# Gated hybrid of dilated-window and latent attention with input and output projections

A Trainium2 kernel in Tile, and a series of changes to it. Each change is traced through the code, then its result is given.

The first phase walks `seq`, two halves of eleven weight groups, and projects 128-row blocks on the PE; results leave PSUM through ScalarE and VectorE and are parked in DRAM tiles by `store` and `flush`. The windowed branch then runs 64 units, eight per head: scores go into `S` tiles, row maxima of three windows are combined by the `m_fwd` and `m_back` steps, and exponentials are turned by `a_trans` and multiplied by V in `p_pv` one unit later. `tail(g)` spreads the finish of head g (denominators, gate, store) over the units that follow it. The latent branch works in chunks of 512 queries through `b_s`, `b_t`, `b_pv` and `b_close`, and the `o_` functions apply the output projection. Tiles of one name share `bufs` slots, and semaphores follow from the tracked reads and writes of each tile.

## The inputs

The reference program's inputs, by name, type and shape:

~~~text
x: float32 [1, 2048, 1024]
positions: int32 [1, 2048]
rel_bias: float32 [32, 8]
norm_gain: float32 [1, 1024]
w_in: float32 [1, 1024, 2976]
a_q_gain: float32 [1, 64]
a_k_gain: float32 [1, 64]
q_c_gain: float32 [1, 256]
w_uq: float32 [1, 256, 768]
kv_c_gain: float32 [1, 128]
w_ukv: float32 [1, 128, 1024]
qn_gain: float32 [1, 64]
qr_gain: float32 [1, 32]
kn_gain: float32 [1, 64]
kr_gain: float32 [1, 32]
w_out: float32 [1, 1024, 1024]
~~~

## The kernel

This version passes the check below. Parts that the changes do not touch are left out, as marked.

~~~python
from contextlib import ExitStack
import numpy as np
import concourse.bass as bass
import concourse.tile as tile
from concourse import mybir
from concourse._compat import with_exitstack
import concourse._compat as _compat
def _warn_once_fixed(msg, *args, **kwargs):
    kwargs.pop("level", None)
    pass
_compat.warn_once_per_call_stack = _warn_once_fixed
_compat.log.warn_once_per_call_stack = _warn_once_fixed
try:
    import concourse.bass as _b
    _b.log.warn_once_per_call_stack = _warn_once_fixed
except Exception:
    pass
F32 = mybir.dt.float32
F32R = mybir.dt.float32r
I32 = mybir.dt.int32
AF = mybir.ActivationFunctionType
OP = mybir.AluOpType
AX = mybir.AxisListType
S = 2048
D = 1024
NB = 16
EPS = 1e-6
NEG = -1e30
TWO_PI_PARTS = (6.28125, 0.00193023681640625, 5.066394805908203e-06, 3.958120942115784e-09,
                1.0231815394945443e-11)
NP = 21
LEAD = 8
LEAD1 = 8
FIRST = 12
ZST = 2
EVD = 1
PVD = 1
LAG = 18
B3 = (1,)
LDS = 3
EXA = 2
ZC = 10
SIDE0 = 24
CUT7 = 15
EARLY = ((0, 0), (0, 2))
SLEAD = 5
XLEAD = 1
QT = (4, 6, 12, 16)
LATE = ((6, 3), (7, 0), (7, 1), (7, 2), (7, 3))
NPT = 5
NPA = 6
WPL = (1,)
MXB = 10
EVA = (0, 0, 0, 1)
EVB = (0, 1)
SCALE_B = 96.0 ** -0.5
QA0, KA0, VA0, ZA0, CQ0, CKV0, KR0, ZB0 = 0, 512, 1024, 1536, 2048, 2304, 2432, 2464
class Pipe:
    def __init__(self):
        self.live = []
    def add(self, stages):
        self.live.append(list(stages))
# ... lines 63 to 69 left out
def weave(a, b):
    n, m = len(a), len(b)
    i = j = 0
    while i < n or j < m:
        if j >= m or (i < n and i * m <= j * n):
            a[i]()
            i += 1
        else:
            b[j]()
            j += 1
def f32(ap):
    return ap.bitcast(F32)
@with_exitstack
def hybrid_kernel(ctx: ExitStack, tc: tile.TileContext, x, positions, rel_bias, norm_gain, w_in,
# ... lines 84 to 87 left out
    PSUM = bass.MemoryType.PSUM
    DRAM = bass.MemoryType.DRAM
# ... lines 90 to 95 left out
    cp = ctx.enter_context(tc.tile_pool(name="consts", bufs=1))
    dr = ctx.enter_context(tc.tile_pool(name="dram", bufs=1, space=DRAM))
    qT = dr.tile([2, 4, 128, S], F32, name="qT")
    kT = dr.tile([2, 4, 128, S], F32, name="kT")
    qN = dr.tile([8, 64, S], F32, name="qN")
    qR = dr.tile([8, 32, S], F32, name="qR")
    kN = dr.tile([8, 64, S], F32, name="kN")
    kR = dr.tile([32, S], F32, name="kR")
    vA = dr.tile([S, 512], F32, name="vA")
    vA2 = dr.tile([S, 512], F32, name="vA2")
    vA3 = dr.tile([S, 512], F32, name="vA3")
    vB = dr.tile([8, S, 64], F32, name="vB")
    GD = [dr.tile([128, S], F32, name=f"GD{i}") for i in range(8)]
    mixD = [dr.tile([64, S], F32, name=f"mixD{i}") for i in range(16)]
    BV = dr.tile([3, 8, 512], F32, name="BV")
    rD = [dr.tile([16, 128], F32, name=f"rD{i}") for i in range(16)]
    biasD = dr.tile([8, 128, 640], F32, name="biasD")
    CM = cp.tile([128, 528], F32, name="CM")
# ... lines 114 to 118 left out
    CNT = CM[:, 248:251]
    mhalf = CM[:, 252:272]
    L32, L32b = CM[:, 272:400], CM[:, 400:528]
    def rstd_pow(dst, src, n):
        pool.tensor_tensor(dst, src, mhalf[:, 0:n], op=OP.pow)
    def bcast_rows(ap, n):
        return bass.AP(tensor=ap.tensor, offset=ap.offset, ap=[[0, 128], [1, n]])
    ST = {n: ExitStack() for n in ("p1", "pz", "ps1", "psz", "pp", "pas", "px", "pa2", "pb0", "pb2", "po1", "po2", "pss", "pso", "psx")}
    def pool_of(n, side, space=None):
        kw = dict(space=space) if space else {}
        return ST[n].enter_context(tc.tile_pool(name=n, bufs=1, side=side, reuse_waits="tile", **kw))
    PZ = pool_of("pz", "right")
# ... lines 131 to 133 left out
    def xtile(shape, dt=F32):
        return P1.tile(shape, dt, name="xt", tag="xt", bufs=3)
    mm_n = [0]
    def mm_tile():
        mm_n[0] += 1
        if mm_n[0] % 3:
            return psZ.tile([128, 512], F32, name="mz", bufs=2)
        return psA.tile([128, 512], F32, name="mm", bufs=1)
    def tp_tile():
        return psA.tile([128, 4, 128], F32, name="tp", bufs=3)
    deferred = []
    ends = []
    def store(dst, src):
        deferred.append((clock[0] + 1, dst, src))
    def flush(always=False):
        while deferred and (always or deferred[0][0] <= clock[0]):
            _, dst, src = deferred.pop(0)
            act.dma_start(dst, src)
    clock = [0]
    ng = cp.tile([128, 8], F32, name="ng")
    hTh, hTl = {}, {}
    XT, RST = {}, {}
    def x_load(b):
        XT[b] = xtile([128, D])
        sp.dma_start(XT[b], xv[b])
    def junk_tile():
        return P1.tile([128, 512], mybir.dt.bfloat16, name="junk", bufs=1)
    def h0(b):
        st = P1.tile([128, 4], F32, name="hst", bufs=3)
        for u in range(2):
            act.activation(junk_tile(), XT[b][:, 512 * u:512 * u + 512], AF.Square, accum_out=st[:, 2 * u:2 * u + 1])
        dve.tensor_tensor(st[:, 1:2], st[:, 0:1], st[:, 2:3], op=OP.add)
        dve.tensor_scalar(st[:, 1:2], st[:, 1:2], 1.0 / D, EPS, op0=OP.mult, op1=OP.add)
        rstd_pow(st[:, 2:3], st[:, 1:2], 1)
        RST[b] = st
    def h1(b):
        dve.tensor_scalar(XT[b], XT[b], RST[b][:, 2:3], None, op0=OP.mult)
    def h2(b):
        c, o = divmod(b, 4)
        if o == 0:
            hTh[c] = PZ.tile([128, 8, 512], F32R, name="hTh", bufs=2)
            hTl[c] = PZ.tile([128, 8, 512], F32R, name="hTl", bufs=2)
        for u in range(2):
            tp = tp_tile()
            for t in range(4):
                k = 4 * u + t
                pe.transpose(tp[:, t, :], XT[b][:, k * 128:(k + 1) * 128], ident)
            dh = hTh[c][:, 4 * u:4 * u + 4, o * 128:(o + 1) * 128]
            dl = hTl[c][:, 4 * u:4 * u + 4, o * 128:(o + 1) * 128]
            act.activation(dh, tp, AF.Copy)
            dve.tensor_sub(dl, tp, f32(dh))
    WH, WL = {}, {}
# ... lines 186 to 189 left out
    G = {"g0": (CQ0, 256, VA0, 64), "g1": (CKV0, 160, VA0 + 64, 128), "g2": (VA0 + 192, 320, 0, 0)}
# ... lines 191 to 195 left out
    ORDER = ("g0 g1 q0 z0 q1 z1 k0 z2 k1 g2 z3".split(), "g0 g1 q0 q1 k0 k1 g2 z0 z1 z2 z3".split())
    seq = [(h, n) for h in range(2) for n in ORDER[h]]
    WRAW = {}
    def w_load(n):
# ... lines 200 to 203 left out
        r = WRAW[n] = PZ.tile([128, 2, 320], F32, name="wraw", bufs=2)
        s = slice(2 * u, 2 * u + 2)
        sp.dma_start(r[:, :, :n0], w_in[:, s, c0:c0 + n0])
        if n1:
            sp.dma_start(r[:, :, n0:n0 + n1], w_in[:, s, c1:c1 + n1])
    def w_split(n):
# ... lines 210 to 213 left out
        if u == 0:
            WH[key] = PZ.tile([128, 8, 320], F32R, name="wh", bufs=2)
            WL[key] = PZ.tile([128, 8, 320], F32R, name="wl", bufs=2)
        w = G[key[1]][1] + G[key[1]][3]
        r = WRAW.pop(n)
        for j in range(2):
            k = 2 * u + j
# ... lines 221 to 235 left out
    pos_i = P1.tile([NB, 128], I32, name="pos_i")
    sp.dma_start(pos_i, positions.rearrange("o (b p) -> (o b) p", p=128))
    invf = P1.tile([128, 16], F32, name="invf")
    sp.dma_start(invf, bcast_rows(cinv, 16))
    gains = {}
    for nm, ap, n in (("qr", qr_gain, 32), ("kr", kr_gain, 32)):
        gains[nm] = P1.tile([128, n], F32, name="g_" + nm)
        sp.dma_start(gains[nm], bcast_rows(ap, n))
    ugain = P1.tile([128, 3], F32, name="ugain")
    sp.dma_start(ugain[:, 0:2], q_c_gain.rearrange("o (k p) -> p (o k)", p=128))
    sp.dma_start(ugain[:, 2:3], kv_c_gain.rearrange("o (k p) -> p (o k)", p=128))
    gcol = P1.tile([128, 6], F32, name="gcol")
    dve.memset(gcol, 1.0)
    for i, ap in enumerate((a_q_gain, a_k_gain, qn_gain, kn_gain)):
        src = bass.AP(tensor=ap.tensor, offset=ap.offset, ap=[[1, 64], [1, 1]])
        sp.dma_start(gcol[0:64, i:i + 1], src)
        sp.dma_start(gcol[64:128, i:i + 1], src)
# ... lines 253 to 256 left out
    dve.scalar_tensor_tensor(gcol[:, 4:5], gcol[:, 0:1], 0.125, gcol[:, 1:2], op0=OP.mult, op1=OP.mult)
    dve.tensor_mul(gcol[:, 5:6], gcol[:, 2:3], gcol[:, 3:4])
    gAcol = gcol[:, 4:5]
    gBcol = gcol[:, 5:6]
    tabs = {}
    def rope_tables():
        a = xtile([128, 4, NB, 16])
        ti = xtile([128, NB, 16], I32)
        pf = P1.tile([128, NB], F32, name="pf")
        pt = P1.tile([NB, 128], F32, name="pt")
        dve.tensor_copy(pt.rearrange("b (r a) -> b r a", r=16), pos_i.rearrange("b (a r) -> b r a", r=16))
        tp = tp_tile()[:, 0, :NB]
        pe.transpose(tp, pt, ident[0:NB, 0:NB])
        dve.tensor_copy(pf, tp)
        ang, t1, t2, t3 = (a[:, i] for i in range(4))
        dve.tensor_tensor(ang, pf[:, :, None].to_broadcast([128, NB, 16]),
                          invf[:, None, :].to_broadcast([128, NB, 16]), op=OP.mult)
        dve.tensor_scalar(ti, ang, 0.15915494309189535, None, op0=OP.mult)
        dve.tensor_copy(t1, ti)
        for part in TWO_PI_PARTS:
            dve.scalar_tensor_tensor(ang, t1, -part, ang, op0=OP.mult, op1=OP.add)
        for cmp_op, lim, add in ((OP.is_gt, 3.1415927410125732, -6.283185307179586),
                                 (OP.is_lt, -3.1415927410125732, 6.283185307179586)):
            dve.tensor_scalar(t1, ang, lim, add, op0=cmp_op, op1=OP.mult)
            dve.tensor_add(ang, ang, t1)
        dve.tensor_scalar(ang, ang, 3.1415925, -3.1415925, op0=OP.min, op1=OP.max)
        for nm in "cs":
            tabs[nm] = P1.tile([128, NB, 16], F32, name="tab_" + nm)
        act.activation(tabs["s"], ang, AF.Sin)
        act.activation(t2, ang, AF.Sin, scale=0.5)
        dve.tensor_mul(t3, t2, t2)
        dve.tensor_scalar(tabs["c"], t3, -2.0, 1.0, op0=OP.mult, op1=OP.add)
    uqh = P1.tile([128, 2, 768], F32R, name="uqh")
    uql = P1.tile([128, 2, 768], F32R, name="uql")
    ukh = P1.tile([128, 1024], F32R, name="ukh")
    ukl = P1.tile([128, 1024], F32R, name="ukl")
    def up_weights(u):
        if u < 2:
            hi, lo, src = uqh[:, u, :], uql[:, u, :], w_uq[:, u, :]
        else:
            hi, lo, src = ukh, ukl, w_ukv
        r = xtile([128, D])[:, :src.shape[1]]
        sp.dma_start(r, src)
        g = ugain[:, u:u + 1]
        act.activation(hi, r, AF.Copy, scale=g)
        dve.scalar_tensor_tensor(lo, r, g, f32(hi), op0=OP.mult, op1=OP.subtract)
    relm = P1.tile([33, 8], F32, name="relm")
# ... lines 304 to 306 left out
    OH = {}
# ... lines 308 to 310 left out
    def bias_mm(i):
# ... lines 312 to 314 left out
        act.activation(st, p[0:8, :], AF.Copy)
        store(BV[i], st)
    def bias_rows(i, u=0):
        n = 256 if i < 2 else 128
        bv, bd = BV[:], biasD[:]
        for row, step, num, back, off in ((((u, 8, 16, 1, 16 * u),),
                                           tuple((32 * b + u, 8, 4, 1, 32 * b + 4 * u) for b in range(4)),
                                           ((0, 1, 128, 1, 0),))[i]):
            sp.dma_start(bass.AP(tensor=bd.tensor, offset=bd.offset + 256 * i + 640 * row,
                                 ap=[[81920, 8], [640 * step, num], [1, n]]),
                         bass.AP(tensor=bv.tensor, offset=bv.offset + 4096 * i + 127 - off,
                                 ap=[[512, 8], [-back, num], [1, n]]))
    cT = P1.tile([128, 8, 3, 128], F32, name="cT")
    krr = P1.tile([128, 8, 32], F32, name="krr")
    PS = {}
# ... lines 330 to 337 left out
    def v_hi(nh, src):
        v = P1.tile([128, 5, 64], F32, name="vst", bufs=2)[:, :nh]
        act.activation(v, src.rearrange("p (h d) -> p h d", d=64), AF.Copy)
        return v
    def v_lo(v, b, h0_):
        n = v.shape[1]
        store(vA[128 * b:128 * b + 128, 64 * h0_:64 * (h0_ + n)], v.rearrange("p h d -> p (h d)"))
    def v_turn(n):
        a, a2, a3 = vA[:], vA2[:], vA3[:]
        o = 512 * 512 * n
        sp.dma_start(bass.AP(tensor=a2.tensor, offset=a2.offset + o, ap=[[65536, 4], [4096, 16], [1, 4096]]),
                     bass.AP(tensor=a.tensor, offset=a.offset + o, ap=[[4096, 4], [16384, 16], [1, 4096]]))
        sp.dma_start(bass.AP(tensor=a3.tensor, offset=a3.offset + 16384 * n, ap=[[65536, 16], [4096, 4], [1, 4096]]),
                     bass.AP(tensor=a.tensor, offset=a.offset + o, ap=[[4096, 16], [65536, 4], [1, 4096]]))
    def qraw_tile():
        return P1.tile([128, 256], F32, name="qraw", bufs=5)
    def unit_g0(key, b):
        st = {}
        def s1():
            ps = PS[key, b]
            m = st["m"] = P1.tile([128, 4], F32, name="cst", bufs=3)
            raw = st["raw"] = qraw_tile()
            act.activation(raw, ps[:, :256], AF.Copy)
            st["v"] = v_hi(1, ps[:, 256:320])
            act.activation(junk_tile()[:, :256], raw, AF.Square, accum_out=m[:, 0:1])
        def s2():
            m = st["m"]
            v_lo(st["v"], b, 0)
            dve.tensor_scalar(m[:, 1:2], m[:, 0:1], 1.0 / 256, EPS, op0=OP.mult, op1=OP.add)
            rstd_pow(m[:, 2:3], m[:, 1:2], 1)
        def s3():
            dve.tensor_scalar(st["raw"], st["raw"], st["m"][:, 2:3], None, op0=OP.mult)
        def s4():
            tp = tp_tile()
            for i in range(2):
                pe.transpose(tp[:, i, :], st["raw"][:, i * 128:(i + 1) * 128], ident)
            act.activation(cT[:, b % 8, 0:2, :], tp[:, 0:2, :], AF.Copy)
        return [lambda: mm_tok(key, 320, b), s1, s2, s3, s4]
    def unit_g1(key, b):
        st = {}
        def s1():
            ps = PS[key, b]
            m = st["m"] = P1.tile([128, 8], F32, name="cst1", bufs=3)
# ... lines 381 to 391 left out
        def s3():
            raw, m = st["raw"], st["m"]
            dve.tensor_scalar(raw[:, :128], raw[:, :128], m[:, 4:5], None, op0=OP.mult)
            kr = raw[:, 128:160]
            dve.scalar_tensor_tensor(kr, kr, m[:, 5:6], gains["kr"], op0=OP.mult, op1=OP.mult)
            for i, nm in enumerate("cs"):
# ... lines 398 to 412 left out
    def unit_qk(key, b, p0, isq):
        st = {}
        def s1():
            raw = st["raw"] = qraw_tile().rearrange("p (h d) -> p h d", d=64)
            sq = st["sq"] = P1.tile([128, 4, 64], F32, name="sq", bufs=2)
            act.activation(raw, PS[key, b][:, :256].rearrange("p (h d) -> p h d", d=64), AF.Copy)
            act.activation(sq, raw, AF.Square)
        def s2():
            m = st["m"] = P1.tile([128, 12], F32, name="qst", bufs=3)
# ... lines 422 to 426 left out
        def s4():
# ... lines 428 to 432 left out
            t = P1.tile([128, 2, 2, 128], F32R, name="qst_", bufs=2)
# ... lines 434 to 446 left out
    def unit_z(key, j, c, row):
        st = {}
        def s0():
            ps = st["ps"] = mm_tile() if P1 is not None else psZ.tile([128, 512], F32, name="mz", bufs=2)
# ... lines 451 to 453 left out
        def s1():
            t = PZ.tile([128, 512], F32, name="zst", bufs=ZST)
# ... lines 456 to 459 left out
    def post(b, kind):
# ... lines 461 to 464 left out
        def split_c():
            ks = slice(0, 2) if isq else slice(2, 3)
            ch = st["ch"] = P1.tile([128, 2, 128], F32R, name="ch", bufs=1)[:, :ks.stop - ks.start]
            cl = st["cl"] = P1.tile([128, 2, 128], F32R, name="cl", bufs=1)[:, :ks.stop - ks.start]
# ... lines 469 to 472 left out
        def up():
            p = st["p"] = [psA.tile([128, 512], F32, name="up", bufs=2) for _ in range(2)]
# ... lines 475 to 483 left out
        def evac():
            st["r"] = P1.tile([128, 1024], F32, name="praw", bufs=3)
# ... lines 486 to 488 left out
        def norm():
            r = st["r"]
            sw = 96 if isq else 64
            sq = st["sq"] = P1.tile([128, 8, 96], F32, name="psq", bufs=1)
            act.activation(sq[:, :, :sw], r[:, :, :sw], AF.Square)
        def norm2():
            sq = st["sq"]
            m = st["m"] = P1.tile([128, 48], F32, name="pst", bufs=2)
# ... lines 497 to 506 left out
        def scale():
            r, m = st["r"], st["m"]
            n = st["n"] = P1.tile([128, 8, 64], F32, name="pn", bufs=2)
# ... lines 510 to 515 left out
        def rope():
            r = st["r"]
            qr = P1.tile([128, 2, 8, 32], F32, name="qrp", bufs=1)
            o = st["o"] = P1.tile([128, 8, 32], F32, name="po_", bufs=1)
# ... lines 520 to 525 left out
        def turned(src, n):
# ... lines 527 to 529 left out
            return tp[:, :n, :], P1.tile([128, 4, 128], F32, name="sg", bufs=2)[:, :n, :]
# ... lines 531 to 565 left out
    RATE = (0.32, 0.4)
    SPLIT8 = ((), (0,), (), (1,), (), (2,), (), (3,))
    SPLIT4 = ((), (0,), (1, 2), (3,))
    late = []
    for gi, (half, nm) in enumerate(seq):
        key = (half, nm)
        units = []
        if nm[0] == "z":
            zi = int(nm[1])
            for c in (2 * half, 2 * half + 1):
                for j in range(2):
                    units.append(unit_z(key, j, c, 2 * zi + j))
        else:
            for b in range(8 * half, 8 * half + 8):
                if nm == "g0":
                    units.append(unit_g0(key, b))
                elif nm == "g1":
                    units.append(unit_g1(key, b))
                elif nm == "g2":
                    units.append(unit_g2(key, b))
                else:
                    units.append(unit_qk(key, b, 2 * int(nm[1]), nm[0] == "q"))
        nu = len(units)
        for i, unit in enumerate(units):
            if half == 1 and nm[0] == "z" and not (todo_bg or bg.live):
                late.append((gi, i, nu, unit))
                continue
            if nm == "g0" and half == 0:
                if i + 3 < 8:
                    x_load(i + 3)
                if i + 2 < 8:
                    h0(i + 2)
            if nm == "g0" and half == 1:
                b = 12 + i
                if i < 1:
# ... lines 601 to 606 left out
            clock[0] += 1
            flush()
            main.add(unit)
            main.tick()
            if nm == "g0" and half == 0 and i + 1 < 8:
                h1(i + 1)
                h2(i + 1)
            for u in (SPLIT8 if nu == 8 else SPLIT4)[i]:
                w_split(4 * gi + 4 + u)
            if half == 0 and gi == 9 and i == 5:
                for b in range(8, 11):
                    x_load(b)
            if half == 0 and gi == 9 and i in (6, 7):
                h0(2 + i)
            if half == 0 and gi == 10:
                if i == 0:
                    h0(10)
# ... lines 624 to 633 left out
                if i == 3:
# ... lines 635 to 640 left out
                    h0(13)
            if nm == "g0" and half == 0 and i == 5:
                rope_tables()
            if nm == "q0" and half == 1 and i in (0, 4):
                v_turn(i // 4)
            if nm == "g1":
                b = 8 * half + i
                todo_bg += [("q", b, clock[0]), ("k", b, clock[0] + 4)]
            credit = min(credit + RATE[half] * (1.5 if nm[0] == "z" else 1.0), 1.5)
            if credit >= 1 and todo_bg and todo_bg[0][2] <= clock[0]:
                credit -= 1
                kind, b, _ = todo_bg.pop(0)
                bg.add(post(b, kind))
            bg.tick()
            while ends:
                ends.pop(0)()
            if misc and not (nm == "g0" and half == 0):
                misc.pop(0)()
    main.drain()
    assert not ends
    while todo_bg:
        kind, b, _ = todo_bg.pop(0)
        bg.add(post(b, kind))
        bg.tick()
# ... lines 665 to 672 left out
    zsteps = []
    late_n = len(late)
    for n, (gi, i, nu, unit) in enumerate(late):
        def f(n=n, gi=gi, i=i, unit=unit):
            clock[0] += 1
            flush()
            unit[0]()
            if n:
                late[n - 1][3][1]()
            for u in SPLIT4[i]:
                w_split(4 * gi + 4 + u)
        zsteps.append(f)
    zsteps.append(lambda: (late[-1][3][1](), flush(True)))
    if dbg == "p1":
        for f in zsteps:
# ... lines 688 to 692 left out
    PP = pool_of("pp", "left")
    PAS = pool_of("pas", "left")
    psS = pool_of("pss", "left", PSUM)
    PA2 = psO = None
    HD = [dict() for _ in range(8)]
# ... lines 698 to 700 left out
    def a_loadq(h):
        HD[h]["Q"] = PAS.tile([128, S], F32R, name="Q", bufs=1)
        sp.dma_start(f32(HD[h]["Q"]), qT[h % 2, h // 2])
    def a_loadk(h, i):
        k = HD[h]["K", i] = PAS.tile([128, S], F32R, name="KH" if i == 0 else "KL", bufs=2)
        for u in range(2):
            sp.dma_start(f32(k[64 * u:64 * u + 64, :]), kT[i, h // 2, 64 * (h % 2):64 * (h % 2) + 64, :])
    def q_turn(h, r):
        H = HD[h]
        src = H["Q"].rearrange("p (b s r a) -> p r b s a", s=4, r=4, a=8)[:, r]
        for w in (3, 2) if r % 2 else (2, 3):
            t = H["Q", w, r] = PAS.tile([128, 512], F32R, name="Q23", bufs=4)
# ... lines 713 to 716 left out
    def a_loadb(h):
        raw = PAS.tile([128, 512], F32, name="braw", tag="Q23", bufs=4)
        b = HD[h]["bias"] = (PA2 if h % 2 else PAS).tile([128, 640], F32, name="bias", bufs=1)
        sp.dma_start(raw, biasD[h][:, 0:512])
        sp.dma_start(b[:, 512:640], biasD[h][:, 512:640])
        HD[h]["braw"] = raw
    def a_turnb(h):
        raw, b = HD[h]["braw"], HD[h]["bias"]
        pool.tensor_copy(b[:, 0:256].rearrange("p (k r a) -> p k r a", k=2, r=16),
                         raw[:, 0:256].rearrange("p (k a r) -> p k r a", k=2, r=16))
        pool.tensor_copy(b[:, 256:512].rearrange("p (k s a) -> p k s a", k=8, s=4),
                         raw[:, 256:512].rearrange("p (k a s) -> p k s a", k=8, s=4))
    def a_loadv(h, w):
        H = HD[h]
        va = (vA, vA2, vA3)[w - 1][:]
        V = H["V", w] = PA2.tile([128, 16, 64], F32, name=f"V{w}", bufs=1)
        sp.dma_start(V, bass.AP(tensor=va.tensor, offset=va.offset + 64 * h, ap=[[512, 128], [65536, 16], [1, 64]]))
    def next_p():
        p_n[0] += 1
        if (p_n[0] - 1) % NP < 10:
            return PP.tile([128, 1024], F32, name="P", bufs=10)
        return PA2.tile([128, 1024], F32, name="Pr", bufs=NP - 10)
    def next_full(i):
        if i:
            return PB2.tile([128, 1024], F32, name="Pr", bufs=4)
        return PP.tile([128, 1024], F32, name="P", bufs=10)
# ... lines 743 to 749 left out
    def s_tile(h, w, m, u):
        H = HD[h]
        if (w, m, u) == (1, 0, 0):
            H["m"] = {1: PP.tile([128, 16], F32, name="m1", bufs=2),
                      2: PP.tile([128, 4, 4], F32, name="m2", bufs=2),
                      3: PP.tile([128, 16], F32, name="m3", bufs=2)}
        if u == 0:
            H["P", w, m] = next_p().rearrange("p (n k) -> p n k", n=4)
        ps = psS.tile([128, 2, 256], F32, name="S", bufs=3)
# ... lines 759 to 768 left out
    def s_red(h, w, m, u):
        H = HD[h]
# ... lines 771 to 781 left out
    def s_tile3(h, m):
        H = HD[h]
# ... lines 784 to 786 left out
        ps = psS.tile([128, 2, 256], F32, name="S", bufs=3)
# ... lines 788 to 793 left out
    def s_red3(h, m):
        H = HD[h]
# ... lines 796 to 803 left out
    def expand8(src, eng=dve):
        e = PP.tile([128, 16, 8], F32, name="E8", bufs=1)
# ... lines 806 to 808 left out
    def spread(src, sel, name, eng=dve):
        e = PP.tile([128, 4, 4, 4], F32, name=name, bufs=1)
        eng.tensor_tensor(e, src, sel, op=OP.mult)
        return e.rearrange("p a b c -> p (a b c)")
    def pick(dst, src, order, sel):
        t = PP.tile([128, 4, 4, 4], F32, name="pk", bufs=1)
# ... lines 815 to 818 left out
    def m_fwd0(h):
        H = HD[h]
        H["e"] = expand8(H["m"][1], pool), spread(
            H["m"][2].rearrange("p r n -> p n r")[:, :, None, :].to_broadcast([128, 4, 4, 4]), mid(R32), "E32", pool)
    def m_fwd1(h):
        H = HD[h]
        e1, e2 = H["e"]
        c = H["c"] = psS.tile([128, 2, 256], F32, name="S", bufs=3)
        pe.matmul(c[:, 0, 0:16], e1, R8, start=True, stop=False, skip_group_check=True)
        pe.matmul(c[:, 1, 0:64], L32, e2, start=False, stop=True, skip_group_check=True)
    def m_fwd2(h):
        H = HD[h]
        c = H["c"]
        mc = H["mc"] = PP.tile([128, 16], F32, name="mc", bufs=2)
# ... lines 833 to 838 left out
    def m_back1(h):
        H = HD[h]
        e1, e2 = H["e"]
        c = H["c"] = psS.tile([128, 2, 256], F32, name="S", bufs=3)
        pe.matmul(c[:, 0, 0:16], e1, R8b, start=True, stop=False, skip_group_check=True)
        pe.matmul(c[:, 1, 0:64], L32b, e2, start=False, stop=True, skip_group_check=True)
    def m_back2(h):
        H = HD[h]
        c = H["c"]
        mb = H["mb"] = PP.tile([128, 2, 16], F32, name="mb", bufs=2)
        dve.tensor_copy(mb[:, 0, :], c[:, 0, 0:16])
        pick(mb[:, 1, :].rearrange("p (r n) -> p r n", r=4), c[:, 1, 0:64], "p n b r -> p r n b", mid(R32))
        H["den"] = {1: PP.tile([128, 16], F32, name="d1", bufs=2),
                    2: PP.tile([128, 4, 4], F32, name="d2", bufs=2),
                    3: PP.tile([128, 16], F32, name="d3", bufs=2)}
    def a_exp(h, w, m, ns=range(4)):
        H = HD[h]
# ... lines 856 to 885 left out
    def a_trans(h, w, m, u):
        H = HD[h]
        tp = psS.tile([128, 4, 128], F32, name="T", bufs=3)
# ... lines 889 to 900 left out
    def a_evac(h, w, m, u):
        H = HD[h]
        tp, k = H.pop(("tp", w, m, u))
        t = H["PT", w, m, u] = PA2.tile([128, 4, 128], F32, name="PT", bufs=NPA)
# ... lines 905 to 908 left out
    def a_pv(h, w, m, u):
        H = HD[h]
        if w < 3 and u == 0:
            H["O", w, m] = psO.tile([128, 512], F32, name="O", bufs=2)
        o = H["O", min(w, 2), m]
        pt = H.pop(("PT", w, m, u))
        V = H["V", w]
# ... lines 916 to 931 left out
    def a_acc(h, w, m):
        H = HD[h]
        if w == 1 and m == 0:
            H["acc"] = PA2.tile([128, S], F32, name="acc", bufs=2)
# ... lines 936 to 944 left out
    def a_den0(h):
        H = HD[h]
        H["e"] = expand8(H["den"][3], pool), spread(H["den"][2].rearrange("p r n -> p n r")[:, :, None, :].to_broadcast([128, 4, 4, 4]),
                            mid(R32b), "E32", pool)
    def a_den1(h):
        H = HD[h]
        e8, e2 = H["e"]
        c = H["c"] = psS.tile([128, 2, 256], F32, name="S", bufs=3)
        pe.matmul(c[:, 0, 0:16], e8, R8b, start=True, stop=False, skip_group_check=True)
        pe.matmul(c[:, 1, 0:64], L32b, e2, start=False, stop=True, skip_group_check=True)
    def a_den2(h):
        H = HD[h]
        c = H["c"]
        rd = H["rden"] = PA2.tile([128, 16], F32, name="rden", bufs=2)
        pick(rd.rearrange("p (n y) -> p n y", n=4), c[:, 1, 0:64], "p n y r -> p n y r",
             R32[:, None, None, :].to_broadcast([128, 4, 4, 4]))
        dve.tensor_tensor(rd, c[:, 0, 0:16], rd, op=OP.add)
        dve.tensor_tensor(rd, H["den"][1], rd, op=OP.add)
        dve.reciprocal(rd, rd)
    def a_shift(h):
        H = HD[h]
        H["bot"] = PA2.tile([64, S], F32, name="bot", bufs=1)
        sp.dma_start(H["bot"], H["acc"][64:128, :])
        H["g"] = PA2.tile([64, S], F32, name="gA_", bufs=1)
        sp.dma_start(H["g"], GD[h // 2][64 * (h % 2):64 * (h % 2) + 64, :])
    def a_rd0(h):
        tp = psS.tile([128, 4, 128], F32, name="T", bufs=3)
        pe.transpose(tp[0:16, 0, :], HD[h]["rden"], ident)
        rt = HD[h]["rt"] = PA2.tile([16, 128], F32, name="rtA", bufs=1)
        dve.tensor_copy(rt, tp[0:16, 0, :])
    def a_rd1(h, m):
        rb = HD[h]["rb", m] = PA2.tile([64, 512], F32, name="rbA", bufs=2)
        dst = rD[h][4 * m:4 * m + 4, :]
        act.dma_start(rb, bass.AP(tensor=dst.tensor, offset=dst.offset, ap=[[0, 64], [1, 512]]))
    def a_gate(h, m):
        g = HD[h]["g"][:, 512 * m:512 * m + 512]
        dve.tensor_tensor(g, HD[h]["rb", m], g, op=OP.mult)
    def a_sum(h, m):
        s = slice(512 * m, 512 * m + 512)
        o = HD[h]["bot"][:, s]
        pool.tensor_tensor(o, HD[h]["acc"][0:64, s], o, op=OP.add)
    def a_out(h, m):
        s = slice(512 * m, 512 * m + 512)
        o = HD[h]["bot"][:, s]
        pool.tensor_tensor(o, o, HD[h]["g"][:, s], op=OP.mult)
    def a_store(h):
        sp.dma_start(mixD[h], HD[h]["bot"])
    def seq_s(h):
        tiles = [(1, m, u) for m in range(4) for u in range(2)]
        for m in range(4):
            tiles += [(2, m, u) for u in range(2)]
            if m % 2 == 0:
                tiles += [(3, 2 * m + u, None) for u in range(4)]
        steps = []
        def do(f, f3, t):
            if t[0] == 3:
                f3(h, t[1])
            else:
                f(h, *t)
        for i in range(25):
            def f(i=i):
                if i in (4, 6, 12, 16):
                    q_turn(h, (4, 6, 12, 16).index(i))
                if i < 24:
                    do(s_tile, s_tile3, tiles[i])
                if i:
                    do(s_red, s_red3, tiles[i - 1])
            steps.append(f)
        if 0 < h < 7:
            steps.insert(18, lambda: a_loadq(h + 1))
            steps.insert(LDS, lambda: (a_loadb(h + 1), a_loadk(h + 1, 0), a_loadk(h + 1, 1)))
        for f in (m_fwd0, m_fwd1, m_fwd2, m_back1, m_back2):
            steps.append(lambda f=f: f(h))
            steps.append(idle)
        return steps
# ... lines 1020 to 1027 left out
            def tile(i):
                if i in QT:
                    q_turn(h, QT.index(i))
                t = tiles[i]
                if t[0] == 3:
                    s_tile3(h, t[1])
                else:
                    s_tile(h, *t)
# ... lines 1036 to 1055 left out
    UNITS = [((1, m, 0), (1, m, 1)) for m in range(4)] + [((2, m, 0), (2, m, 1), (3, m, 0)) for m in range(4)]
# ... lines 1057 to 1061 left out
    def p_pv(h, i):
        for t in UNITS[i]:
            a_pv(h, *t)
        m = i % 4
        a_acc(h, 1 if i < 4 else 3, m)
    def a_outt(h, m):
        H = HD[h]
        s = slice(512 * m, 512 * m + 512)
        o, g = H["bot"][:, s], H["g"][:, s]
        tp = psS.tile([128, 4, 128], F32, name="T", bufs=3)
        for d in range(4):
            pe.transpose(tp[:, d, :], H["rden"][:, 4 * m + d:4 * m + d + 1].to_broadcast([128, 128]), ident)
        dve.tensor_tensor(g, tp[0:64].rearrange("p a b -> p (a b)"), g, op=OP.mult)
        dve.tensor_tensor(o, H["acc"][0:64, s], o, op=OP.add)
        pool.tensor_tensor(o, o, g, op=OP.mult)
    def tail(h):
        if h > 5:
            return {0: [lambda: a_den0(h)], 1: [lambda: a_den1(h), lambda: a_den2(h)], 3: [lambda: a_shift(h)],
                    5: [lambda: a_outt(h, 0)], 6: [lambda: a_outt(h, 1)],
                    7: [lambda: a_outt(h, 2), lambda: a_outt(h, 3), lambda: a_store(h)]}
        out = {0: [lambda: a_den0(h)], 1: [lambda: a_den1(h), lambda: a_den2(h)], 2: [lambda: a_rd0(h)],
               3: [lambda: act.dma_start(rD[h], HD[h]["rt"])], 4: [lambda: a_shift(h)],
               5: [lambda: a_rd1(h, 0), lambda: a_rd1(h, 1)], 6: [lambda: a_sum(h, 0), lambda: a_sum(h, 1)],
               7: [lambda: a_gate(h, 0), lambda: a_gate(h, 1), lambda: a_sum(h, 2), lambda: a_sum(h, 3)],
               8: [lambda: a_rd1(h, 2), lambda: a_rd1(h, 3), lambda: a_out(h, 0), lambda: a_out(h, 1)]}
        k = 9 if h == 5 else 10
        out[k] = [lambda: a_gate(h, 2), lambda: a_gate(h, 3)]
        out[k + 1] = [lambda: a_out(h, 2), lambda: a_out(h, 3)]
        out.setdefault(k + 1 if h == 5 else 12, []).append(lambda: a_store(h))
        return out
# ... lines 1092 to 1096 left out
    v_turn(2)
    v_turn(3)
# ... lines 1099 to 1112 left out
    HB = [dict() for _ in range(8)]
    PB0 = PB2 = PO1 = PO2 = None
    WO, MX = {}, {}
    def o_raw(k):
        return (PO1 if k < 4 else PO2).tile([128, D], F32, name="oraw", bufs=1 if k < 4 else 2)
    def o_w(k):
        p = PO1 if k < 4 else PO2
        hi = p.tile([128, D], F32R, name=f"woh{k}")
        lo = p.tile([128, D], F32R, name=f"wol{k}")
# ... lines 1122 to 1126 left out
    def o_mix(c, k):
        if c == 0 and k < 3:
            hi = PO1.tile([128, 512], F32R, name=f"mh{k}")
            lo = PO1.tile([128, 512], F32R, name=f"ml{k}")
        else:
            hi = PO2.tile([128, 512], F32R, name="mh", bufs=MXB)
            lo = PO2.tile([128, 512], F32R, name="ml", bufs=MXB)
        r = PO1.tile([128, 512], F32, name="mraw1") if c == 0 and k < 3 else PO2.tile([128, 512], F32, name="mraw", bufs=2)
# ... lines 1135 to 1139 left out
    def o_mm(b, k):
        c, o = divmod(b, 4)
        if k == 0:
            XO[b] = PO2.tile([128, D], F32, name="xo", bufs=4)
            sp.dma_start(XO[b], xv[b])
            PSO[b] = [psX.tile([128, 512], F32, name="po", bufs=8) for _ in range(2)]
# ... lines 1146 to 1154 left out
    XO, PSO = {}, {}
    def b_raw(h, which, u):
        H = HB[h]
        r = PB0.tile([96, 512], F32, name="qkraw", bufs=3)
        c = slice(512 * u, 512 * u + 512)
        sp.dma_start(r[0:64], (kN if which == "k" else qN)[h, :, c])
        sp.dma_start(r[64:96], kR[:, c] if which == "k" else qR[h, :, c])
        H["raw", which, u] = r
    def b_split(h, which, u):
        H = HB[h]
        if u == 0:
            p = PB2 if h % 2 else PB0
            H[which, "h"] = p.tile([96, S], F32R, name=which + "Bh", bufs=1)
            H[which, "l"] = p.tile([96, S], F32R, name=which + "Bl", bufs=1)
        rv = H.pop(("raw", which, u))
        hi, lo = (H[which, t][:, 512 * u:512 * u + 512] for t in "hl")
        pool.tensor_scalar(hi, rv, 1.0, None, op0=OP.mult)
        pool.tensor_sub(lo, rv, f32(hi))
    def b_loadv(h):
        H = HB[h]
        va = vB[h]
        H["V"] = (PB2 if h % 2 else PB0).tile([128, 16, 64], F32, name="VB", bufs=1)
        sp.dma_start(H["V"], va.rearrange("(j p) d -> p j d", p=128))
    def b_loadg(h):
        H = HB[h]
        H["g"] = PB2.tile([64, S], F32, name="gB_", bufs=2)
# ... lines 1181 to 1183 left out
    def b_s(h, c, d, pc):
        H = HB[h]
        i = 4 * c + d
        if pc == 0:
            H["P", c, d] = []
            H["ms", c, d] = PX.tile([128, 8], F32, name="msB", bufs=7)
        if pc % 2 == 0:
# ... lines 1191 to 1196 left out
            else:
                p = PB2.tile([128, 512], F32, name="Ph", bufs=8)
# ... lines 1199 to 1204 left out
        ps = psS.tile([128, 512], F32, name="S", bufs=3)
# ... lines 1206 to 1215 left out
    def b_exp(h, c, d):
        H = HB[h]
# ... lines 1218 to 1220 left out
        if d == 0:
            H["den", c] = PX.tile([128, 2, 4], F32, name="denB", bufs=3)
# ... lines 1223 to 1225 left out
    def b_t(h, c, j):
        H = HB[h]
        d0 = max(0, j - 4 * c)
        tp = psS.tile([128, 4, 128], F32, name="T", bufs=3)
        for d in range(d0, 4):
            pe.transpose(tp[:, d, :], p_part(h, c, d, 128 * j, 128), ident)
        pt = PX.tile([128, 4, 128], F32, name="ptB", bufs=NPT)
        if EVB[(h * 5 + c * 3 + j) % len(EVB)]:
            dve.tensor_copy(pt[:, d0:, :], tp[:, d0:, :])
        else:
            act.activation(pt[:, d0:, :], tp[:, d0:, :], AF.Copy)
        if (c, j) == (0, 1):
            pool.memset(pt[:, 0, :], 0.0)
            d0 = 0
        H["pt", c, j] = pt, d0
    def b_pv(h, c, j):
        H = HB[h]
        if j == 0:
            H["O", c] = psO.tile([128, 4, 128], F32, name="O", bufs=2)
        V, o = H["V"], H["O", c]
        for e in range(2):
            pt, d0 = H.pop(("pt", c, j + e))
            pe.matmul(o[64 * e:64 * e + 64, d0:, :], V[:, j + e, :], pt[:, d0:, :], start=(j == 0),
                      stop=(j == 4 * c + 2), skip_group_check=True)
    def b_den0(h, c):
        H = HB[h]
        rd = H["rd"] = PX.tile([128, 4], F32, name="rdB", bufs=2)
        den = H["den", c]
        if c > 1:
            dve.tensor_tensor(rd, den[:, 0, :], den[:, 1, :], op=OP.add)
            dve.reciprocal(rd, rd)
        else:
            dve.reciprocal(rd, den[:, 0, :])
    def b_den1(h, c):
        H = HB[h]
        rd = H["rd"]
        tp = H["tpd"] = psS.tile([128, 4, 128], F32, name="T", bufs=3)
        if (h, c) != (7, 3):
            pe.transpose(tp[0:4, 0, :], rd, ident)
            rt = PX.tile([4, 128], F32, name="rtB", bufs=1)
            dve.tensor_copy(rt, tp[0:4, 0, :])
            dst = rD[8 + h][4 * c:4 * c + 4, :]
            sp.dma_start(dst, rt)
            rb = H["rb"] = PB2.tile([64, 512], F32, name="rbB", bufs=2)
            sp.dma_start(rb, bass.AP(tensor=dst.tensor, offset=dst.offset, ap=[[0, 64], [1, 512]]))
        else:
            for d in range(4):
                pe.transpose(tp[:, d, :], rd[:, d:d + 1].to_broadcast([128, 128]), ident)
    def b_out(h, c):
        H = HB[h]
        via = (h, c) != (7, 3)
        tp, rb = H["tpd"], H.get("rb")
        o = H["O", c]
        ob = PB2.tile([64, 4, 128], F32, name="obB", bufs=1)
# ... lines 1280 to 1290 left out
    def b_pre(h):
        ws = [(w, u) for w in "kq" for u in range(4)] if h else [(w, u) for u in range(4) for w in "kq"]
        out = []
        for i, (w, u) in enumerate(ws):
            def f(i=i, w=w, u=u):
                for j in (range(3) if i == 0 else (i + 2,)):
                    if j < 8:
                        b_raw(h, *ws[j])
                b_split(h, w, u)
            out.append(f)
        return out
    def b_blocks_s(h, c):
        out = []
        for d in range(4):
            for pc in range(c + 1):
                def f(d=d, pc=pc):
                    b_s(h, c, d, pc)
                    if pc == c:
                        b_exp(h, c, d)
                out.append(f)
        return out
    def b_blocks_p(h, c):
        out = []
        for j in range(0, 4 * c + 4, 2):
            def f(j=j):
                if j == 0:
                    b_den0(h, c)
                b_t(h, c, j)
                b_t(h, c, j + 1)
                if j:
                    b_pv(h, c, j - 2)
                elif (h, c) != (0, 0):
                    b_close(*((h, c - 1) if c else (h - 1, 3)))
                if j == (2 if (h, c) != (7, 3) else 14) and (h, c) != (0, 0):
                    b_den1(h, c)
            out.append((j, f))
        return out
    def b_close(h, c):
        b_pv(h, c, 4 * c + 2)
        b_out(h, c)
    def b_side_s(h):
        side = {}
        if h < 7:
            for i, f in enumerate(b_pre(h + 1)):
                side.setdefault((12 if h else SIDE0) + 2 * i, []).append(f)
            side.setdefault(29 if h else 37, []).append(lambda: b_loadv(h + 1))
            side.setdefault(31 if h else 38, []).append(lambda: b_loadg(h + 1))
        return side
    groups = [f for h in range(1, 8) for f in s_groups(h)]
    mstep = {}
    for h in range(1, 8):
        mstep[8 * h - SLEAD + 1] = lambda h=h: (m_fwd1(h), m_fwd2(h))
        mstep[8 * h - SLEAD + 2] = lambda h=h: (m_back1(h), m_back2(h))
    units = [(h, i) for h in range(8) for i in range(8)]
    E = mybir.EngineType
    with tc.manual_schedule(engines={E.PE, E.DVE, E.Activation, E.Pool, E.SP}):
        gn = 0
        for n, (h, i) in enumerate(units):
# ... lines 1349 to 1359 left out
            for f in reds[:k - nr]:
                f()
            for j, t in enumerate(UNITS[i]):
                a_trans(h, *t)
                a_evac(h, *t)
# ... lines 1365 to 1374 left out
            if n in mstep:
                mstep[n]()
            late = []
            for g in (h - 2, h - 1):
                if g >= 0:
                    for f in tail(g).get(n - 8 * g - 8, ()):
                        if n - 8 * g - 8 == 1:
                            f()
                        else:
                            late.append(f)
            if n:
                p_pv(*units[n - 1])
            if "b3" in HD[h]:
                HD[h].pop("b3")()
            for g in now:
                g[2]()
            for f in late:
                f()
# ... lines 1393 to 1397 left out
            if n + SLEAD == 55:
                ST["pas"].close()
                PX = pool_of("px", "left")
                zero = PX.tile([128, 1], F32, name="zero")
                dve.memset(zero, 0.0)
                TRI = PX.tile([128, 512], F32, name="TRI")
                sp.dma_start(TRI, ctri)
                PB0 = pool_of("pb0", "left")
                pre, s0, s1 = b_pre(0), b_blocks_s(0, 0), b_blocks_s(0, 1)
# ... lines 1407 to 1411 left out
        p_pv(7, 7)
        ends = [f for k in sorted(tail(7)) for f in tail(7)[k]]
        for f in early + ends[:4]:
            f()
# ... lines 1416 to 1424 left out
    for n, shape, k, dt in (("obB", [64, 4, 128], 1, F32),
                            ("Ph", [128, 512], 8, F32), ("Pr", [128, 1024], 4, F32)):
        PB2.tile(shape, dt, name=n, bufs=k)
# ... lines 1428 to 1432 left out
    for h in range(7):
        for k, fs in b_side_s(h).items():
            side[40 * h + k] = fs
    late = [f for k in range(4) for f in (lambda k=k: o_w(k), lambda k=k: o_mix(0, k))][:7]
    ns = 24
    with tc.manual_schedule(engines={mybir.EngineType.PE}):
        for i, (h, c, j, f) in enumerate(p_all):
            if i < 2:
                continue
            while ns < min(2 * i + LAG, len(s_all)):
                for g in side.get(ns, ()):
                    g()
                s_all[ns]()
# ... lines 1446 to 1511 left out
_INS = ['x', 'positions', 'rel_bias', 'norm_gain', 'w_in', 'a_q_gain', 'a_k_gain', 'q_c_gain', 'w_uq',
        'kv_c_gain', 'w_ukv', 'qn_gain', 'qr_gain', 'kn_gain', 'kr_gain', 'w_out']
_CONSTS = ['cmat', 'ctri', 'conehot', 'cinv']
_OUTS = [((1, 2048, 1024), 'float32')]
def kernel(**inputs):
# ... lines 1517 to 1524 left out
    for name in _INS + _CONSTS:
        a = _np.ascontiguousarray(inputs[name] if name in inputs else consts[name])
        arrays[f"in_{name}_dram"] = a
        args.append(nc.dram_tensor(f"in_{name}_dram", a.shape, _mybir.dt.from_np(a.dtype), kind="ExternalInput").ap())
    for i, (shape, dtype) in enumerate(_OUTS):
        dt = _mybir.dt.from_np(_np.dtype(dtype))
        args.append(nc.dram_tensor(f"out_{i}_dram", shape, dt, kind="ExternalOutput").ap())
# ... lines 1532 to 1537 left out
~~~

## The check

Each version is built for the chip and then run in the instruction-level simulator with its race detector on. The run must end, and the outputs must be finite and agree with the reference within bounds. A version can fail by a data race (a PSUM bank conflict among them), a semaphore race, a deadlock, NaN or inf, wrong values, a read of memory that it has not written, or a refusal by the build. The simulator fills memory that was never written with NaN and refuses most reads of bytes that still belong to an earlier tile. Tile gives a tile its slot at its first write; tiles of one tag take their slots in the order in which the code first writes them, while other ready work may be reordered; a deadlock over slots is found when the kernel is built.

## Change 1, to the kernel above

This one passes the check and is taken as given; a later change starts from it.

~~~diff
--- before.py
+++ after.py
@@ -143,12 +143,12 @@
         return psA.tile([128, 4, 128], F32, name="tp", bufs=3)
     deferred = []
     ends = []
-    def store(dst, src):
-        deferred.append((clock[0] + 1, dst, src))
+    def store(dst, src, eng=act):
+        deferred.append((clock[0] + 1, dst, src, eng))
     def flush(always=False):
         while deferred and (always or deferred[0][0] <= clock[0]):
-            _, dst, src = deferred.pop(0)
-            act.dma_start(dst, src)
+            _, dst, src, eng = deferred.pop(0)
+            eng.dma_start(dst, src)
     clock = [0]
     ng = cp.tile([128, 8], F32, name="ng")
     hTh, hTl = {}, {}
~~~

## Change 2, to the kernel above

This one passes the check and is taken as given; a later change starts from it.

~~~diff
--- before.py
+++ after.py
@@ -1079,16 +1079,13 @@
             return {0: [lambda: a_den0(h)], 1: [lambda: a_den1(h), lambda: a_den2(h)], 3: [lambda: a_shift(h)],
                     5: [lambda: a_outt(h, 0)], 6: [lambda: a_outt(h, 1)],
                     7: [lambda: a_outt(h, 2), lambda: a_outt(h, 3), lambda: a_store(h)]}
-        out = {0: [lambda: a_den0(h)], 1: [lambda: a_den1(h), lambda: a_den2(h)], 2: [lambda: a_rd0(h)],
-               3: [lambda: act.dma_start(rD[h], HD[h]["rt"])], 4: [lambda: a_shift(h)],
-               5: [lambda: a_rd1(h, 0), lambda: a_rd1(h, 1)], 6: [lambda: a_sum(h, 0), lambda: a_sum(h, 1)],
-               7: [lambda: a_gate(h, 0), lambda: a_gate(h, 1), lambda: a_sum(h, 2), lambda: a_sum(h, 3)],
-               8: [lambda: a_rd1(h, 2), lambda: a_rd1(h, 3), lambda: a_out(h, 0), lambda: a_out(h, 1)]}
-        k = 9 if h == 5 else 10
-        out[k] = [lambda: a_gate(h, 2), lambda: a_gate(h, 3)]
-        out[k + 1] = [lambda: a_out(h, 2), lambda: a_out(h, 3)]
-        out.setdefault(k + 1 if h == 5 else 12, []).append(lambda: a_store(h))
-        return out
+        return {0: [lambda: a_den0(h)], 1: [lambda: a_den1(h), lambda: a_den2(h)], 2: [lambda: a_rd0(h)],
+                3: [lambda: act.dma_start(rD[h], HD[h]["rt"]), lambda: a_shift(h)],
+                5: [lambda: a_rd1(h, 0), lambda: a_rd1(h, 1), lambda: a_sum(h, 0), lambda: a_sum(h, 1)],
+                6: [lambda: a_gate(h, 0), lambda: a_gate(h, 1), lambda: a_sum(h, 2), lambda: a_sum(h, 3)],
+                7: [lambda: a_out(h, 0), lambda: a_out(h, 1), lambda: a_rd1(h, 2), lambda: a_rd1(h, 3)],
+                8: [lambda: a_gate(h, 2), lambda: a_gate(h, 3)], 9: [lambda: a_out(h, 2), lambda: a_out(h, 3)],
+                10: [lambda: a_store(h)]}
     a_loadb(0)
     a_turnb(0)
     a_loadq(0)
@@ -1313,14 +1310,14 @@
         out = []
         for j in range(0, 4 * c + 4, 2):
             def f(j=j):
+                if j:
+                    b_pv(h, c, j - 2)
+                elif (h, c) != (0, 0):
+                    b_close(*((h, c - 1) if c else (h - 1, 3)))
                 if j == 0:
                     b_den0(h, c)
                 b_t(h, c, j)
                 b_t(h, c, j + 1)
-                if j:
-                    b_pv(h, c, j - 2)
-                elif (h, c) != (0, 0):
-                    b_close(*((h, c - 1) if c else (h - 1, 3)))
                 if j == (2 if (h, c) != (7, 3) else 14) and (h, c) != (0, 0):
                     b_den1(h, c)
             out.append((j, f))
@@ -1372,24 +1369,18 @@
                 f()
             for f in reds[k:]:
                 f()
-            if n in mstep:
-                mstep[n]()
-            late = []
-            for g in (h - 2, h - 1):
-                if g >= 0:
-                    for f in tail(g).get(n - 8 * g - 8, ()):
-                        if n - 8 * g - 8 == 1:
-                            f()
-                        else:
-                            late.append(f)
             if n:
                 p_pv(*units[n - 1])
             if "b3" in HD[h]:
                 HD[h].pop("b3")()
             for g in now:
                 g[2]()
-            for f in late:
-                f()
+            if n in mstep:
+                mstep[n]()
+            for g in (h - 2, h - 1):
+                if g >= 0:
+                    for f in tail(g).get(n - 8 * g - 8, ()):
+                        f()
             if i == 5 and h < 7:
                 a_loadv(h + 1, 1)
             if i == 1 and h:
~~~

## Change 3, on top of change 2

~~~diff
--- before.py
+++ after.py
@@ -143,12 +143,12 @@
         return psA.tile([128, 4, 128], F32, name="tp", bufs=3)
     deferred = []
     ends = []
-    def store(dst, src):
-        deferred.append((clock[0] + 1, dst, src))
+    def store(dst, src, eng=act):
+        deferred.append((clock[0] + 1, dst, src, eng))
     def flush(always=False):
         while deferred and (always or deferred[0][0] <= clock[0]):
-            _, dst, src = deferred.pop(0)
-            act.dma_start(dst, src)
+            _, dst, src, eng = deferred.pop(0)
+            eng.dma_start(dst, src)
     clock = [0]
     ng = cp.tile([128, 8], F32, name="ng")
     hTh, hTl = {}, {}
@@ -641,8 +641,6 @@
                     h0(13)
             if nm == "g0" and half == 0 and i == 5:
                 rope_tables()
-            if nm == "q0" and half == 1 and i in (0, 4):
-                v_turn(i // 4)
             if nm == "g1":
                 b = 8 * half + i
                 todo_bg += [("q", b, clock[0]), ("k", b, clock[0] + 4)]
@@ -1310,14 +1308,14 @@
         out = []
         for j in range(0, 4 * c + 4, 2):
             def f(j=j):
+                if j == 0:
+                    b_den0(h, c)
+                b_t(h, c, j)
+                b_t(h, c, j + 1)
                 if j:
                     b_pv(h, c, j - 2)
                 elif (h, c) != (0, 0):
                     b_close(*((h, c - 1) if c else (h - 1, 3)))
-                if j == 0:
-                    b_den0(h, c)
-                b_t(h, c, j)
-                b_t(h, c, j + 1)
                 if j == (2 if (h, c) != (7, 3) else 14) and (h, c) != (0, 0):
                     b_den1(h, c)
             out.append((j, f))
~~~

The change adds an engine argument to `store`, removes the `v_turn` calls made during `q0` of the second half, and puts `b_den0` and `b_t` back ahead of `b_pv`/`b_close`. Two things are to be checked: whether `b_close` still finds its own chunk's `H["tpd"]` and `H["rb"]`, and whether every row of `vA2` and `vA3` that `a_loadv` reads has been written.

`b_den1(h, c)` sets `H["tpd"]` and `H["rb"]` at j == 2 of chunk c (it is not called here for (0, 0), and for (7, 3) it runs at j == 14 and sets no `rb`). `b_close` for that chunk runs at j == 0 of the following one, ahead of the next `b_den1`. `b_den0`, now in front of it, sets `H["rd"]`, while `b_out` takes `tpd`, `rb` and its own `O`. With `b_t` first, four `ptB` tiles are live out of `NPT = 5`. This place holds.

`v_turn(n)` starts at `o = 512 * 512 * n` and writes 4 x 16 runs of 4096 elements of `vA2`, which are rows 512n to 512n + 511. The removed call `v_turn(i // 4)` at i = 0 and 4 supplied n = 0 and 1. `v_turn(2)` and `v_turn(3)` remain and fill rows 1024 to 2047; `v_lo` stores to `vA` only. `a_loadv(h, 2)` reads 128 partitions by 16 rows spaced 128 apart, all 2048 rows, so half of what it reads was never written and is NaN.

`vA3` has the same hole, the lower 64 rows of each 128. Whichever of the two is loaded first, half of what is read is NaN.

Verdict: it produces NaN or inf.

Result: the version produced NaN or inf.

~~~text
NonfiniteError: vA2_67 has 65536 nan elements, 50%
~~~

## Change 4, on top of change 1

~~~diff
--- before.py
+++ after.py
@@ -341,14 +341,13 @@
         return v
     def v_lo(v, b, h0_):
         n = v.shape[1]
-        store(vA[128 * b:128 * b + 128, 64 * h0_:64 * (h0_ + n)], v.rearrange("p h d -> p (h d)"))
-    def v_turn(n):
-        a, a2, a3 = vA[:], vA2[:], vA3[:]
-        o = 512 * 512 * n
-        sp.dma_start(bass.AP(tensor=a2.tensor, offset=a2.offset + o, ap=[[65536, 4], [4096, 16], [1, 4096]]),
-                     bass.AP(tensor=a.tensor, offset=a.offset + o, ap=[[4096, 4], [16384, 16], [1, 4096]]))
-        sp.dma_start(bass.AP(tensor=a3.tensor, offset=a3.offset + 16384 * n, ap=[[65536, 16], [4096, 4], [1, 4096]]),
-                     bass.AP(tensor=a.tensor, offset=a.offset + o, ap=[[4096, 16], [65536, 4], [1, 4096]]))
+        cols = slice(64 * h0_, 64 * (h0_ + n))
+        v = v.rearrange("p h d -> p (h d)")
+        store(vA[128 * b:128 * b + 128, cols], v)
+        store(vA3[:].rearrange("(i m a) c -> m i a c", i=16, a=8)[b, :, :, cols], v, sp)
+        for x in range(4):
+            store(vA2[:].rearrange("(n j x a) c -> n x j a c", n=4, j=4, a=8)[b // 4, 4 * (b % 4) + x, :, :, cols],
+                  v[32 * x:32 * x + 32], sp)
     def qraw_tile():
         return P1.tile([128, 256], F32, name="qraw", bufs=5)
     def unit_g0(key, b):
@@ -641,8 +640,6 @@
                     h0(13)
             if nm == "g0" and half == 0 and i == 5:
                 rope_tables()
-            if nm == "q0" and half == 1 and i in (0, 4):
-                v_turn(i // 4)
             if nm == "g1":
                 b = 8 * half + i
                 todo_bg += [("q", b, clock[0]), ("k", b, clock[0] + 4)]
@@ -1094,8 +1091,6 @@
     a_loadq(0)
     a_loadk(0, 0)
     a_loadk(0, 1)
-    v_turn(2)
-    v_turn(3)
     weave(zsteps[:ZC], seq_s(0))
     a_loadq(1)
     a_loadk(1, 0)
@@ -1372,24 +1367,18 @@
                 f()
             for f in reds[k:]:
                 f()
-            if n in mstep:
-                mstep[n]()
-            late = []
-            for g in (h - 2, h - 1):
-                if g >= 0:
-                    for f in tail(g).get(n - 8 * g - 8, ()):
-                        if n - 8 * g - 8 == 1:
-                            f()
-                        else:
-                            late.append(f)
             if n:
                 p_pv(*units[n - 1])
             if "b3" in HD[h]:
                 HD[h].pop("b3")()
             for g in now:
                 g[2]()
-            for f in late:
-                f()
+            if n in mstep:
+                mstep[n]()
+            for g in (h - 2, h - 1):
+                if g >= 0:
+                    for f in tail(g).get(n - 8 * g - 8, ()):
+                        f()
             if i == 5 and h < 7:
                 a_loadv(h + 1, 1)
             if i == 1 and h:
~~~

The change writes `vA2` and `vA3` directly from `v_lo` on the `sp` queue, deletes `v_turn`, and moves `mstep` and all tail calls behind `p_pv` and `g[2]`. Two things are to be checked: whether the rearranged destinations put each row where `v_turn` put it, and whether `m_back2` and `a_den2` still produce `mb`, `den` and `rden` before their readers.

`v_turn(n)` sent `vA` row 512n + 32y + 8j + a to `vA2` row 512n + 128j + 8y + a. The view `(n j x a)` has that same destination; with n = b // 4 and index 4(b % 4) + x, partition 32x + 8j + a of block b is `vA` row 512n + 32(4(b % 4) + x) + 8j + a. For `vA3` both forms send row 128b + 8i + a to 128i + 8b + a. The groups' V widths, 64 + 128 + 320, fill 512 columns. All six entries of one `v_lo` carry one stamp, and `flush(True)` behind `bg.drain()` issues any left after `main.drain()`.

`mstep[n]()` and each tail step are still called once. At units 8h - 4 and 8h - 3 the crossed `p_pv` works on head h - 1. `m_back2` makes `mb` and `den` at 8h - 3; `a_trans` for head h starts at 8h, and `a_den0` reads `den` at 8h + 8. `a_den2` makes `rden` at step 1, directly behind `a_den1`, and `a_rd0` reads it at step 2, `a_outt` at step 5. Every producer stays ahead, and in the unit loop each `c` on tag `S` is still read by the call directly behind the one that writes it, after the `reds` loops.

Verdict: it passes the check.

Result: the version passed the check.

## Change 5, on top of change 4

~~~diff
--- before.py
+++ after.py
@@ -1076,15 +1076,23 @@
             return {0: [lambda: a_den0(h)], 1: [lambda: a_den1(h), lambda: a_den2(h)], 3: [lambda: a_shift(h)],
                     5: [lambda: a_outt(h, 0)], 6: [lambda: a_outt(h, 1)],
                     7: [lambda: a_outt(h, 2), lambda: a_outt(h, 3), lambda: a_store(h)]}
+        if h == 5:
+            return {0: [lambda: a_den0(h)], 1: [lambda: a_den1(h), lambda: a_den2(h)], 2: [lambda: a_rd0(h)],
+                    3: [lambda: act.dma_start(rD[h], HD[h]["rt"]), lambda: a_shift(h)],
+                    5: [lambda: a_rd1(h, 0), lambda: a_rd1(h, 1), lambda: a_sum(h, 0), lambda: a_sum(h, 1)],
+                    6: [lambda: a_gate(h, 0), lambda: a_gate(h, 1), lambda: a_sum(h, 2), lambda: a_sum(h, 3)],
+                    7: [lambda: a_out(h, 0), lambda: a_out(h, 1), lambda: a_rd1(h, 2), lambda: a_rd1(h, 3)],
+                    8: [lambda: a_gate(h, 2), lambda: a_gate(h, 3)],
+                    9: [lambda: a_out(h, 2), lambda: a_out(h, 3), lambda: a_store(h)]}
         out = {0: [lambda: a_den0(h)], 1: [lambda: a_den1(h), lambda: a_den2(h)], 2: [lambda: a_rd0(h)],
                3: [lambda: act.dma_start(rD[h], HD[h]["rt"])], 4: [lambda: a_shift(h)],
                5: [lambda: a_rd1(h, 0), lambda: a_rd1(h, 1)], 6: [lambda: a_sum(h, 0), lambda: a_sum(h, 1)],
                7: [lambda: a_gate(h, 0), lambda: a_gate(h, 1), lambda: a_sum(h, 2), lambda: a_sum(h, 3)],
                8: [lambda: a_rd1(h, 2), lambda: a_rd1(h, 3), lambda: a_out(h, 0), lambda: a_out(h, 1)]}
-        k = 9 if h == 5 else 10
+        k = 10 if h < 4 else 9
         out[k] = [lambda: a_gate(h, 2), lambda: a_gate(h, 3)]
         out[k + 1] = [lambda: a_out(h, 2), lambda: a_out(h, 3)]
-        out.setdefault(k + 1 if h == 5 else 12, []).append(lambda: a_store(h))
+        out.setdefault(12 if h < 4 else 10, []).append(lambda: a_store(h))
         return out
     a_loadb(0)
     a_turnb(0)
@@ -1288,7 +1296,7 @@
         out = []
         for i, (w, u) in enumerate(ws):
             def f(i=i, w=w, u=u):
-                for j in (range(3) if i == 0 else (i + 2,)):
+                for j in (range(3 if h else 0) if i == 0 else (i + 2,)):
                     if j < 8:
                         b_raw(h, *ws[j])
                 b_split(h, w, u)
@@ -1367,18 +1375,24 @@
                 f()
             for f in reds[k:]:
                 f()
+            if n in mstep:
+                mstep[n]()
+            late = []
+            for g in (h - 2, h - 1):
+                if g >= 0:
+                    for f in tail(g).get(n - 8 * g - 8, ()):
+                        if n - 8 * g - 8 == 1:
+                            f()
+                        else:
+                            late.append(f)
             if n:
                 p_pv(*units[n - 1])
             if "b3" in HD[h]:
                 HD[h].pop("b3")()
             for g in now:
                 g[2]()
-            if n in mstep:
-                mstep[n]()
-            for g in (h - 2, h - 1):
-                if g >= 0:
-                    for f in tail(g).get(n - 8 * g - 8, ()):
-                        f()
+            for f in late:
+                f()
             if i == 5 and h < 7:
                 a_loadv(h + 1, 1)
             if i == 1 and h:
@@ -1392,6 +1406,8 @@
                 TRI = PX.tile([128, 512], F32, name="TRI")
                 sp.dma_start(TRI, ctri)
                 PB0 = pool_of("pb0", "left")
+                for u in range(3):
+                    b_raw(0, "kqk"[u], u // 2)
                 pre, s0, s1 = b_pre(0), b_blocks_s(0, 0), b_blocks_s(0, 1)
                 early = pre[:4] + s0 + pre[4:6] + s1[:4] + pre[6:] + [lambda: b_loadv(0)] + s1[4:]
             if n + SLEAD > 56:
~~~

The change retimes the tails of heads 4 and 5, returns `mstep` and the step-1 tail calls ahead of `p_pv`, and issues head 0's first three `b_raw` loads when `PB0` opens. Two things are to be checked: whether those loads match, once each, the pieces `b_split` pops, and whether each head is done with `bot` and `gA_` before the next `a_shift`.

For head 0, `ws` begins (k, 0), (q, 0), (k, 1). The new loop calls `b_raw(0, "kqk"[u], u // 2)`, which gives exactly these three, and `range(3 if h else 0)` keeps `b_pre(0)` from loading them again. Its later steps load `ws[i + 2]` for i = 1 to 5, entries 3 to 7. Each of the eight is loaded once, and `b_split` pops it once. `qkraw` has three slots: entry 3 is loaded in step 1, after step 0 has split entry 0.

Heads 0 to 3 shift at step 4 and store at 12. The next head's step 4 is the same unit, and the loop visits `h - 2` before `h - 1`, so the store enters `late` first. Head 4 also shifts at 4; it ends its `a_out` calls and stores at 10, before head 5's shift at step 11 on head 4's count. Head 5 stores at 9, before head 6's shift at 11. Gates precede outputs: steps 9 and 10 for head 4, 8 and 9 for head 5. `mstep` and the step-1 calls each run once, and the other steps once through `late`.

Verdict: it passes the check.

Result: the version passed the check.
